# A change to a kernel

A Trainium2 kernel in raw Bass. Each change is traced through the code before it is run; then its result is given, and at the end why.

## The inputs

From the reference program:

~~~python
D_MODEL = 1024
BATCH = 1
SEQ = 512
DEPTH = 2
N_A_LAYERS = DEPTH // 2
N_B_LAYERS = DEPTH - N_A_LAYERS
SSM_EXPAND = 2
D_INNER = SSM_EXPAND * D_MODEL
SSM_HEAD_DIM = 64
SSM_HEADS = D_INNER // SSM_HEAD_DIM
SSM_GROUPS = 4
SSM_STATE = 128
CONV_WIDTH = 4
CHUNK = 256
CONV_DIM = D_INNER + 2 * SSM_GROUPS * SSM_STATE
SSM_IN_DIM = D_INNER + CONV_DIM + SSM_HEADS
MLA_HEADS = 16
QK_NOPE = 64
QK_ROPE = 32
V_HEAD = 64
Q_LORA = 384
KV_LORA = 256
ROPE_BASE = 10000.0
Q_BLOCK = 128
MLA_IN_DIM = Q_LORA + MLA_HEADS * V_HEAD
EPS = 1e-6
DEPTH_2 = 1
CHUNK_2 = 128
A_WIDTH = D_MODEL
A_HEADS = 8
A_HEAD_DIM = A_WIDTH // A_HEADS
B_WIDTH = D_MODEL
B_GROUPS = 16
B_GROUP_DIM = B_WIDTH // B_GROUPS
CONV_WIDTH_2 = 3
D_FF = ((8 * D_MODEL // 3 + 127) // 128) * 128
N_IN = 2 * A_WIDTH + 3 * B_WIDTH + 2 * D_MODEL
_drawn_inputs = setup_inputs
def setup_inputs(seed=0):
    out = dict(first_inputs(seed))
    for name, value in second_inputs(seed + 1).items():
        if name != "x":
            out[name + "_2"] = value
    return out
def setup_inputs(seed=0):
    import zlib
    import numpy as np
    out = dict(_drawn_inputs(seed))
    spreads = {}
    factors = {'g_pre': 3.906,
     'ssm_conv_b': 4.161,
     'ssm_g_out': 6.064,
     'kv_g_in': 8.0,
     'kv_g_latent': 8.0,
     'mla_g_q': 8.0,
     'g_final': 82.313,
     'sgu_norm_2': 100.375,
     'sgu_b_2': 92.041,
     'ffn2_norm_2': 20.116,
     'ssm_D': 2.926,
     'ffn1_norm_2': 8.0,
     'mix_norm_2': 3.879,
     'conv_w_2': 3.138,
     'w_proj_b_2': 3.172}
    for name, (base, spread) in spreads.items():
        noise = np.random.default_rng([zlib.crc32(name.encode()), seed]).standard_normal(out[name].shape)
        drawn = base * np.exp(spread * noise) if base else spread * noise
        out[name] = __import__('jax').numpy.asarray(drawn.astype(out[name].dtype))
    for name, factor in factors.items():
        out[name] = (out[name] * factor).astype(out[name].dtype)
    return out
~~~

## The kernel

This version passes the check below. Parts that the changes do not touch are left out, as marked.

~~~python
from collections import defaultdict
from contextlib import ExitStack
import numpy as np
import concourse.bass as bass
from concourse import mybir
F32 = mybir.dt.float32
F32R = mybir.dt.float32r
BF16 = mybir.dt.bfloat16
I32 = mybir.dt.int32
ACT = mybir.ActivationFunctionType
ALU = mybir.AluOpType
AX = mybir.AxisListType
D = 1024
S = 512
KT = D // 128
EPS = 1e-6
# ... lines 17 to 19 left out
AHEAD = NS - 1
N_CONST = 17
EARLY = [32, 36, 16, 17, 18, 0, 1, 19, 2]
BIG = -3.0e38
SCALE = 96 ** -0.5
MAGIC = 12582912.0
PI = float(np.float32(np.pi)) - 2e-7
OFF = [0, 512, 896, 1152]
# ... lines 28 to 33 stand in the diff
        ("sgu_norm", 8), ("conv_w2", 24), ("ffn2_norm", 8), ("final_norm", 8), ("dt_bias", 1), ("A_log", 1),
        ("inv", 1), ("sign", 1)]
def vec_columns():
    at, out = 0, {}
    for name, n in VECS:
        out[name] = (at, n)
        at += n
# ... lines 41 to 157 left out
    tile(19, [(5, ("spread", 1)), (7, ("tok", 0))])
# ... lines 159 to 190 left out
class Sem:
# ... lines 192 to 194 left out
    def next(self):
        self.n += 1
        return self.h, self.n
# ... lines 198 to 201 left out
    def up(self):
        self.n += 1
        return self.h
class Waits:
    def __init__(self, engine):
        self.engine = engine
        self.met = {}
    def wait_ge(self, sem, value):
        if self.met.get(sem.name, 0) < value:
            self.met[sem.name] = value
            self.engine.wait_ge(sem, value)
class Banks:
    def __init__(self):
        self.bank, self.full, self.empty, self.before, self.top = {}, {}, {}, {}, {}
    def place(self, key, bank, full, empty):
        self.bank[key], self.full[key], self.empty[key] = bank, full, empty
        self.before[key] = self.top.get(bank)
        self.top[bank] = key
class Ring:
    def __init__(self, ids):
        self.ids, self.at = ids, 0
    def next(self):
        b = self.ids[self.at % len(self.ids)]
        self.at += 1
        return b
class Squares:
# ... lines 228 to 230 left out
    def add(self, key):
# ... lines 232 to 244 left out
def build_in(nc, dr, out, top):
    def sem(name):
        return top.enter_context(nc.semaphore(name))
# ... lines 248 to 256 left out
    H = sb("H", [128, KT, S])
    SQ = [sb(f"SQ{i}", [128, S]) for i in range(2)]
    ACC = sb("ACC", [128, S])
    TB = sb("TB", [128, S])
    RS = sb("RS", [128, S])
    cols, nv = vec_columns()
    vec = sb("vec", [128, nv])
    ident = sb("ident", [128, 128])
    ones = sb("ones", [128, 128])
    identb = sb("identb", [128, 128], BF16)
    mneg = sb("mneg", [128, 128], BF16)
    SV, SS, RN, RQ, RT, RP, GV, GW, GN = [sb(n, [128, 4]) for n in ("SV", "SS", "RN", "RQ", "RT", "RP", "GV", "GW",
                                                                     "GN")]
    gain2 = sb("gain2", [128, KT])
    PB = [top.enter_context(nc.psum_tensor(f"pb{i}", [128, S], F32)) for i in range(8)]
# ... lines 272 to 280 left out
    before = low("before", [128, 128], F32, ph2)
# ... lines 282 to 343 left out
    def col(name, i=0):
        at = cols[name][0] + i
        return vec[:, at:at + 1]
    s_raw = [sem(f"s_raw{i}") for i in range(NR)]
    s_x = [sem(f"s_x{i}") for i in range(KT)]
    s_dw = sem("s_dw")
    s_vec, s_pos, s_bias, s_ws, s_out = sem("s_vec"), sem("s_pos"), sem("s_bias"), sem("s_ws"), sem("s_out")
    s_hi, s_lo, s_unit = sem("s_hi"), sem("s_lo"), sem("s_unit")
    s_xhi, s_xlo = sem("s_xhi"), sem("s_xlo")
    s_res = sem("s_res")
    s_sq, s_fold, s_sums, s_sv = sem("s_sq"), sem("s_fold"), sem("s_sums"), sem("s_sv")
    s_groot, s_root, s_spread, s_rs, s_vroot = [sem("s_" + n) for n in ("groot", "root", "spread", "rs", "vroot")]
    s_const, s_warm = sem("s_const"), sem("s_warm")
    s_xsq, s_xall = sem("s_xsq"), sem("s_xall")
    a_step, v_step, g_step = Chain(sem("s_act_step")), Chain(sem("s_dve_step")), Chain(sem("s_pool_step"))
    s_dww, s_dtraw, s_dtev, s_dtabs, s_dtexp, s_dt = [sem("s_dt" + n) for n in ("w", "raw", "ev", "abs", "exp", "")]
    s_nega, s_cum, s_prior, s_pv = sem("s_nega"), sem("s_cum"), sem("s_prior"), sem("s_pv")
    s_cm, s_hq, s_chh, s_chl = sem("s_cm"), sem("s_hq"), sem("s_chh"), sem("s_chl")
    s_flip, s_nct, s_cmt = sem("s_flip"), sem("s_nct"), sem("s_cmt")
    s_u, s_conv, s_silu = sem("s_u"), sem("s_conv"), sem("s_silu")
    s_mix, s_cb, s_tok, s_xd = sem("s_mix"), sem("s_cb"), sem("s_tok"), sem("s_xd")
    s_dec, s_ll, s_mul, s_y, s_yn = sem("s_dec"), sem("s_ll"), sem("s_mul"), sem("s_y"), sem("s_yn")
    s_zed, s_zsilu, s_zg, s_ynorm = sem("s_zed"), sem("s_zsilu"), sem("s_zg"), sem("s_ynorm")
    s_yhi, s_ylo = sem("s_yhi"), sem("s_ylo")
    s_rotarg, s_sin, s_rot = sem("s_rotarg"), sem("s_sin"), sem("s_rot")
    s_craw, s_kr, s_krope, s_ckhi, s_cklo = [sem("s_" + n) for n in ("craw", "kr", "krope", "ckhi", "cklo")]
    s_cqhi, s_cqlo = sem("s_cqhi"), sem("s_cqlo")
    s_rk, s_tq, s_sg, s_sgs, s_v, s_vt = sem("s_rk"), sem("s_tq"), sem("s_sg"), sem("s_sgs"), sem("s_v"), sem("s_vt")
    s_qp, s_qe, s_qt, s_kh = sem("s_qp"), sem("s_qe"), sem("s_qt"), sem("s_kh")
    s_sc, s_low, s_exp, s_tot = sem("s_sc"), sem("s_low"), sem("s_exp"), sem("s_tot")
    s_pwd, s_pwa, s_turn, s_pt = sem("s_pwd"), sem("s_pwa"), sem("s_turn"), sem("s_pt")
    s_val, s_ot, s_gain, s_mlo = sem("s_val"), sem("s_ot"), sem("s_gain"), sem("s_mlo")
    s_hn, s_ga, s_gs, s_up, s_hg, s_hhi, s_hlo = [sem("s_" + n) for n in ("hn", "ga", "gs", "up", "hg", "hhi", "hlo")]
    s_vg, s_vsq, s_vgn, s_ug, s_ugg = [sem("s_" + n) for n in ("vg", "vsq", "vgn", "ug", "ugg")]
# ... lines 378 to 383 stand in the diff
    POOL_LO = range(unit["qa", 0], unit["qb", 3] + 1)
    DVE_HI = range(unit["qa", 0], unit["mla_out", 1] + 1)
    steps, last_gates, tail = ssm_steps()
    convs = [x[1] for x in steps if x[0] == "conv"]
    conv_no = {n: i for i, n in enumerate(convs)}
    spreads = {n: i for i, n in enumerate(("x", "g0", "g1", "g2", "g3", "kv", "ck", "cq", "both", "first", "mix", "f2",
                                           "fin0", "fin1"))}
    sums_no = {n: i + 1 for i, n in enumerate(("x", "g0", "g1", "g2", "g3", "kv", "ck", "cq", "m1", "m2", "mx", "f2",
                                               "fin0", "fin1"))}
    rooted = {n: (s_root, i + 1) for i, n in enumerate(("x", "kv", "first", "both", "mx", "f2", "fin0", "fin1"))}
    rooted.update({n: (s_groot, i + 1) for i, n in enumerate(("g0", "g1", "g2", "g3", "ck", "cq"))})
    rooted["mix"] = rooted["mx"]
    root_of = {"both": RQ, "ck": RT, **{n: GN for n in ("g0", "g1", "g2", "g3", "cq")}}
    taken = {n: i + 1 for i, n in enumerate(("x", "g0", "g1", "g2", "g3", "kv", "ck", "cq", "m", "m2", "mx", "f2", "fin0",
# ... lines 398 to 402 left out
    sizes = {"g0": 4, "g1": 4, "g2": 4, "g3": 4, "kv": 8, "ck": 2, "cq": 3, "m1": 8, "m2": 8, "mx": 8, "f2": 8,
             "fin": 7}
# ... lines 405 to 415 left out
    bk = Banks()
    ring, tring, cring = Ring([4, 5, 0, 1, 7, 6, 0, 3, 0]), Ring([2, 3]), Ring([4, 5])
    for what, n, *more in steps:
        if what == "tile":
            if n == 2:
                tring = Ring([2, 7])
            if n == 33:
                ring = Ring([1, 0])
# ... lines 424 to 462 left out
    ring = Ring([0, 1, 2, 4])
# ... lines 464 to 468 left out
    ring = Ring([4, 5, 6, 0, 1])
# ... lines 470 to 497 left out
    ring = Ring([7, 1, 0])
    place_project(-1)
    ring = Ring([7, 1])
    for h in range(18):
        if h == 1:
            ring = Ring([0, 1])
# ... lines 504 to 521 left out
    ring = Ring([4, 5, 6, 1, 2])
    for n in range(3, 8):
        bk.place(("mo", n), ring.next(), whole("mla_out", n), (s_res, 8 + n + 1))
    def place_ffn(f):
        ring = Ring([0, 1, 2, 4, 5, 6, 7] if f == 0 else [1, 2, 4, 5, 6, 7, 0])
        name = f"ffn{f + 1}"
        for j in range(2 * FT):
            up, t = j % 2, j // 2
            bk.place((name, up, t), ring.next(), whole(name + "_in", FT * up + t),
                     (s_up if up else s_ga, FT * f + t + 1))
            if f == 0 and j == 1:
                bk.place("sum m", 3, (s_sums, sums_no["m2"]), (s_sv, taken["m2"]))
            if f == 0 and j == READY[0]:
                bk.place("spread both", 3, (s_spread, spreads["both"] + 1), (s_rs, 3))
            if f == 0 and j == READY[0] + 2:
                bk.place("spread first", 3, (s_spread, spreads["first"] + 1), (s_hn, 8))
            if f == 1 and j == 0:
                bk.place("sum f2", 3, (s_sums, sums_no["f2"]), (s_sv, taken["f2"]))
            if f == 1 and j == READY[1]:
                bk.place("spread f2", 3, (s_spread, spreads["f2"] + 1), (s_rs, 5))
        for c in range(KT if f == 0 else KT - 1):
            bk.place((name, 2, c), ring.next(), whole(name + "_out", 3 * c + 2), (s_res, 16 * (f + 1) + c + 1))
        if f == 1:
            for p in range(2):
# ... lines 546 to 552 stand in the diff
            bk.place(("vg", hf, i), ((4, 5, 6, 7), (0, 1, 2, 4))[hf][i], whole("mix_v", 4 * hf + 3),
                     (s_vg, 4 * hf + i + 1))
        if hf == 0:
            bk.place("sum mx", 3, (s_sums, sums_no["mx"]), (s_sv, taken["mx"]))
        else:
            bk.place("spread mix", 3, (s_spread, spreads["mix"] + 1), (s_rs, 4))
    ring, mring = Ring([5, 6, 7]), Ring([0, 1, 2, 4])
    for j in range(10):
        if j < 8:
            bk.place(("ug", j), ring.next(), whole("mix_in", j), (s_ug, j + 1))
        if j >= 2:
            bk.place(("mt", j - 2), mring.next(), (s_mt, j - 1), (s_g1, j - 1))
    ring = Ring([0, 1, 2, 4, 5, 6, 7])
    for j in range(8):
        bk.place(("c1", j), ring.next(), whole("mix_in", 16 + j), (s_c1, j + 1))
        bk.place(("mid", j), ring.next(), whole("mix_in", 24 + j), (s_mid, j + 1))
        bk.place(("cw", j), ring.next(), whole("mix_in", 8 + j), (s_cwx, j + 1))
    for j in range(8):
        for p in range(2):
            bk.place(("e", j, p), ring.next(), whole("mix_in", 32 + 8 * p + j), (s_e, 2 * j + p + 1))
            bk.place(("proj", j, p), ring.next(), whole(("proj_a", "proj_b")[p], j), (s_proj, 2 * j + p + 1))
# ... lines 574 to 584 left out
    def _(e):
        w = Waits(e)
        e.dma_start(H[:, 0, :], dr["x"][0]).then_inc(s_x[0], 16)
        for j in range(len(seq)):
# ... lines 589 to 592 left out
            if j == 0:
                for t in range(1, KT):
                    e.dma_start(H[:, t, :], dr["x"][t]).then_inc(s_x[t], 16)
            if j == unit["ffn1_out", 23] + AHEAD + NR:
                w.wait_ge(*whole("ffn1_out", 23))
                w.wait_ge(s_xlo, tile_x(5, 7))
                w.wait_ge(s_sq, sq.square["mx", 7])
                e.dma_start(BB[:, :], dr["sgu_b"]).then_inc(s_bias, 16)
# ... lines 601 to 610 stand in the diff
        w = Waits(e)
        n_unit = [0]
        def take(name, n):
            j = unit[name, n]
            assert j == n_unit[0]
            n_unit[0] += 1
            w.wait_ge(s_lo, j + 1)
            return wr[j % NS], wl[j % NS]
        def opened(key):
            old = bk.before[key]
            if old is not None:
                w.wait_ge(*bk.empty[old])
            return PB[bk.bank[key]]
# ... lines 624 to 627 left out
        def sums(key, at=0, bank=None):
            b = "sum " + (key if bank is None else bank)
            o = opened(b) if at == 0 else PB[bk.bank[b]]
# ... lines 631 to 639 left out
        def spread(key):
# ... lines 641 to 645 left out
            m.then_inc(s_spread, 1)
# ... lines 647 to 657 left out
        def ssm_side(what, *m):
# ... lines 659 to 667 left out
            elif what == "flip":
# ... lines 669 to 672 left out
                e.transpose(o[:, 128:256], CM[:, :], ident[:, :]).then_inc(s_flip, 1)
# ... lines 674 to 751 left out
        def latents():
# ... lines 753 to 777 left out
            for hf in range(2):
                for i in range(4):
# ... lines 780 to 782 left out
                    tk = slice(128 * i, 128 * i + 128)
# ... lines 784 to 824 left out
        def turn_most(h):
            w.wait_ge(s_pwd, h + 1)
            w.wait_ge(s_pwa, h + 1)
            turn(opened(("pt", h, 0)), h, 0, 0).then_inc(s_turn, 1)
# ... lines 829 to 831 left out
        def turn_rest(h):
            turn(opened(("pt", h, 2)), h, 2, 0).then_inc(s_turn, 1)
# ... lines 834 to 885 left out
        def ffn(f):
            name = f"ffn{f + 1}"
            def side(j):
# ... lines 889 to 891 left out
                if f == 0 and j == READY[0]:
                    spread("both")
                if f == 0 and j == READY[0] + 2:
                    spread("first")
                if f == 1 and j == 0:
                    sums("f2")
                if f == 1 and j == READY[1]:
                    spread("f2")
# ... lines 900 to 902 left out
            for c in range(KT if f == 0 else KT - 1):
                o = opened((name, 2, c))
                for n in range(3):
                    r, l = take(name + "_out", 3 * c + n)
                    for k in range(8 if n < 2 else 6):
                        t = 8 * n + k
                        w.wait_ge(s_hlo, FT * f + t + 1)
# ... lines 910 to 923 stand in the diff
            w.wait_ge(*rooted[f"fin{p}"])
            for i in (2 * p, 2 * p + 1):
                m = e.transpose(o[:, 128 * i:128 * i + 128], RN[:, i:i + 1].to_broadcast([128, 128]), ident[:, :])
            m.then_inc(s_spread, 1)
        def last_tile():
            parts = []
            for p in range(2):
# ... lines 931 to 938 stand in the diff
                        parts.append(take("ffn2_out", 21 + t // 8))
                    r, l = parts[t // 8]
                    w.wait_ge(s_hlo, FT + t + 1)
                    s = slice(128 * (t % 8), 128 * (t % 8) + 128)
                    m = three(o[:, tk], r[:, s], l[:, s], HRS[1][:, t, tk], HLS[1][:, t, tk], t == 0, t == FT - 1)
                m.then_inc(s_last, 1)
            last_sums(1)
            last_spread(1)
        def second_mixer():
            for hf in range(2):
                for k in range(4):
                    r, l = take("mix_v", 4 * hf + k)
                    for t in (2 * k, 2 * k + 1):
                        c = slice(512 * (t % 2), 512 * (t % 2) + 512)
                        if t == 6 and hf == 0:
                            sums("mx")
                        if t == 6 and hf == 1:
                            spread("mix")
                        w.wait_ge(s_xlo, tile_x(5, t))
                        for i in range(4):
                            o = opened(("vg", hf, i)) if t == 0 else PB[bk.bank["vg", hf, i]]
                            tk = slice(128 * i, 128 * i + 128)
# ... lines 961 to 998 left out
    def _(e):
# ... lines 1000 to 1002 left out
        def hi():
# ... lines 1004 to 1011 left out
            e.activation(wr[j % NS][:, 0:width(j)], raw[j % NR][:, 0:width(j)], ACT.Copy).then_inc(s_hi, 1)
        def square(key, src, gain=1.0):
            i = sq.slot.get(key)
            if i is None:
                e.activation(accs[key[0]][:, :], src, ACT.Square, scale=gain).then_inc(s_sq, 1)
# ... lines 1017 to 1019 left out
            e.activation(SQ[i][:, :], src, ACT.Square, scale=gain).then_inc(s_sq, 1)
        def x_hi(t, src, gain):
            if gain is None:
                e.activation(XR[:, t, :], src, ACT.Copy).then_inc(s_xhi, 1)
            else:
                e.activation(XR[:, t, :], src, ACT.Copy, scale=gain).then_inc(s_xhi, 1)
# ... lines 1026 to 1038 left out
        def side(what, *m):
            if what == "prior":
                w.wait_ge(s_cm, 1)
                e.activation(HQ[:, :], CM[:, :], ACT.Copy).then_inc(s_hq, 1)
# ... lines 1043 to 1046 left out
            elif what == "flip":
                w.wait_ge(*bk.full["flip"])
                e.activation(CMT[:, :, :].rearrange("p a b -> p (a b)"), PB[3][:, 128:256], ACT.Copy).then_inc(c.up(), 1)
# ... lines 1050 to 1052 left out
                e.activation(DTT[:, :, :].rearrange("p a b -> p (a b)"), PB[3][:, 0:128], ACT.Copy).then_inc(s_nct, 1)
        def decays(q):
            for h in (2 * q, 2 * q + 1):
                v = LL[q % 2][:, h % 2, :]
                o = PB[bk.bank["decay", h]]
                w.wait_ge(*bk.full["decay", h])
# ... lines 1059 to 1071 left out
                e.activation(diag, diag, ACT.Exp, scale=-1.0).then_inc(s_ll, 1)
        def y_hi(t):
            w.wait_ge(s_ynorm, t + 1)
            e.activation(YR[:, t, :], YN[:, t, :], ACT.Copy).then_inc(s_yhi, 1)
        def after_residual(stage, n, session, st, gain):
            w.wait_ge(s_res, 8 * stage + n + 1)
# ... lines 1078 to 1080 left out
        def first_mixer():
            done = False
            for what, n, *more in steps:
# ... lines 1084 to 1091 left out
                elif what == "dt" and n == 1:
                    w.wait_ge(s_dtabs, 1)
                    e.activation(T1[:, :], T1[:, :], ACT.Exp, scale=-1.0).then_inc(s_dtexp, 1)
# ... lines 1095 to 1131 left out
        def latents():
# ... lines 1133 to 1143 left out
            for i, n in enumerate(MLA_ORDER):
                hi()
                if i == 0:
                    for t in range(2):
                        w.wait_ge(s_craw, t + 1)
                        w.wait_ge(s_rot, 1)
                        e.activation(CK[:, 0, t, :], craw[t], ACT.Copy, scale=col("kv_g_latent", t)).then_inc(s_ckhi, 1)
                        square(("ck", t), craw[t])
                if n < 3:
                    w.wait_ge(s_craw, 3 + n)
                    e.activation(CQ[:, 0, n, :], craw[2 + n], ACT.Copy, scale=col("g_q", n)).then_inc(s_cqhi, 1)
# ... lines 1155 to 1159 left out
            for hf in range(2):
                hi()
                for i in range(4):
                    w.wait_ge(*bk.full["v", hf, i])
                    w.wait_ge(s_groot, 5)
                    e.activation(VT[:, i, 512 * hf:512 * hf + 512], PB[bk.bank["v", hf, i]][:, :], ACT.Copy,
                                 scale=RT[:, i:i + 1]).then_inc(s_vt, 1)
        def turned(h, piece, b, c0, c1):
# ... lines 1168 to 1170 left out
            e.activation(PT[h % 2][:, c0:c1], PB[b][:, 0:c1 - c0], ACT.Copy).then_inc(s_pt, 1)
        def attention():
            hi()
            hi()
            for h in range(18):
# ... lines 1176 to 1186 left out
                if h < 16:
# ... lines 1188 to 1191 left out
                    for i, b, at in ((3, 2, 0), (2, 3, 0), (0, 3, 384), (1, 4, 0)):
                        n = 128 * (i + 1)
                        e.activation(pp[:, POFF[i]:POFF[i] + n], PB[b][:, at:at + n], ACT.Exp, bias=sm[:, 1, i:i + 1],
                                     scale=SCALE, accum_out=sm[:, 2, i:i + 1]).then_inc(s_exp, 1)
# ... lines 1196 to 1202 left out
            for n in range(6):
                hi()
                w.wait_ge(s_res, 8 + n + 1)
# ... lines 1206 to 1208 left out
            w.wait_ge(s_res, 15)
# ... lines 1210 to 1212 left out
            w.wait_ge(s_res, 16)
# ... lines 1214 to 1218 left out
        def ffn(f, gain):
            for j in range(2 * FT):
                hi()
                for i in ffn_turn(f, j):
# ... lines 1223 to 1226 left out
                    else:
                        w.wait_ge(s_hg, FT * f + t + 1)
                        e.activation(HRS[f][:, t, :], UPS[f][t % 2][:, :], ACT.Copy).then_inc(s_hhi, 1)
# ... lines 1230 to 1234 left out
        def second_mixer():
            for hf in range(2):
                for k in range(4 + hf):
                    hi()
                for i in range(4):
                    part = VG[:, i, 512 * hf:512 * hf + 512]
                    w.wait_ge(*bk.full["vg", hf, i])
                    w.wait_ge(*rooted["mx"])
                    e.activation(part, PB[bk.bank["vg", hf, i]][:, :], ACT.Gelu_apprx_tanh,
                                 scale=RN[:, i:i + 1]).then_inc(s_vg, 1)
                    w.wait_ge(s_vg, 4 * hf + i + 1)
                    e.activation(SQ[i % 2][:, :], part, ACT.Square, accum_out=vs[:, i, hf:hf + 1]).then_inc(s_vsq, 1)
            for j in range(10):
                if 1 <= j < 8:
                    hi()
                if j >= 2:
                    i = (j - 2) % 3
                    w.wait_ge(s_gu, j - 1)
                    e.activation(YA[:, 0, j - 2, :], G1[i][:, :], ACT.Copy).then_inc(s_yahi, 1)
# ... lines 1254 to 1256 left out
            for j in range(8):
# ... lines 1258 to 1260 left out
                e.activation(YB[:, 0, j, :], CW[j % 2][:, :], ACT.Copy).then_inc(s_ybhi, 1)
            for j in range(8):
# ... lines 1263 to 1269 left out
                e.activation(MG[:, 0, j, :], CW[j % 2][:, :], ACT.Copy).then_inc(s_mghi, 1)
# ... lines 1271 to 1276 left out
        e.activation(RQ[:, :], RQ[:, :], ACT.Square)
        w.wait_ge(s_vec, 16)
        for t in range(KT):
            w.wait_ge(s_x[t], 16)
            x_hi(t, H[:, t, :], col("g_pre0", t))
            if t == 0:
                hi()
        for t in range(KT):
            if t == 2:
                hi()
            e.activation(xsq[t], H[:, t, :], ACT.Square).then_inc(s_xsq, 1)
        hi()
        e.activation(negA[:, :], col("A_log"), ACT.Exp).then_inc(c.up(), 1)
        first_mixer()
        latents()
        attention()
# ... lines 1293 to 1305 stand in the diff
        c = v_step
        n_lo = [0]
        def lo():
            j = n_lo[0]
            n_lo[0] += 1
            if j >= len(seq):
                return
            if j in DVE_HI:
# ... lines 1314 to 1323 left out
        def fold(*key):
# ... lines 1325 to 1329 left out
            e.tensor_tensor(acc[:, :], acc[:, :], SQ[i][:, :], ALU.add).then_inc(s_fold, 1)
# ... lines 1331 to 1340 left out
        def newton(dst, done, k=slice(0, 4)):
            e.tensor_scalar(dst[:, k].bitcast(I32), SV[:, k].bitcast(I32), -0.5, float(0x5F3759DF), ALU.mult,
                            ALU.add).then_inc(c.up(), 1)
            for i in range(3):
                w.wait_ge(c.h, c.n)
                e.scalar_tensor_tensor(out=SS[:, k], in0=dst[:, k], scalar=1.0, in1=dst[:, k], op0=ALU.mult,
                                       op1=ALU.mult).then_inc(c.up(), 1)
                w.wait_ge(c.h, c.n)
                e.scalar_tensor_tensor(out=SS[:, k], in0=SS[:, k], scalar=-0.5, in1=SV[:, k], op0=ALU.mult,
                                       op1=ALU.mult).then_inc(c.up(), 1)
                w.wait_ge(c.h, c.n)
                m = e.scalar_tensor_tensor(out=dst[:, k], in0=SS[:, k], scalar=1.5, in1=dst[:, k], op0=ALU.add,
                                           op1=ALU.mult)
                m.then_inc(done if i == 2 and done is not None else c.up(), 1)
        def root(key, n=D):
            w.wait_ge(*bk.full["sum " + key])
            e.tensor_scalar(SV[:, :], PB[3][:, 0:4], 1.0 / n, EPS, ALU.mult, ALU.add).then_inc(s_sv, 1)
            w.wait_ge(s_sv, taken[key])
            newton(RN, s_root)
        def row_scale(key):
            b = bk.bank["spread " + key]
            w.wait_ge(*bk.full["spread " + key])
            e.tensor_copy(RS[:, :], PB[b][:, :]).then_inc(s_rs, 1)
        def sum_of(key, n):
            w.wait_ge(*bk.full["sum " + key])
            if key != "g0":
                w.wait_ge(s_groot, rooted[key][1] - 1)
            e.tensor_scalar(GV[:, :], PB[bk.bank["sum " + key]][:, 0:4], 1.0 / n, EPS, ALU.mult, ALU.add).then_inc(s_sv, 1)
        def softplus():
            b = PB[bk.bank["dt"]]
            w.wait_ge(*bk.full["dt"])
# ... lines 1372 to 1377 left out
            e.tensor_scalar(DT[:, :], DT[:, :], col("dt_bias"), None, ALU.add).then_inc(c.up(), 1)
# ... lines 1379 to 1381 left out
        def softplus_end():
            w.wait_ge(s_dtexp, 1)
            e.tensor_scalar(T2[:, :], T1[:, :], 2.0, None, ALU.add).then_inc(c.up(), 1)
            w.wait_ge(c.h, c.n)
            e.reciprocal(T3[:, :], T2[:, :]).then_inc(c.up(), 1)
# ... lines 1387 to 1401 left out
            e.scalar_tensor_tensor(out=DT[:, :], in0=T3[:, :], scalar=2.0, in1=DT[:, :], op0=ALU.mult,
                                   op1=ALU.add).then_inc(s_dt, 1)
# ... lines 1404 to 1407 left out
            e.tensor_tensor_scan(CM[:, :], T2[:, :], T1[:, :], 0.0, ALU.mult, ALU.add).then_inc(s_cum, 1)
# ... lines 1409 to 1416 left out
        def side(what, *m):
# ... lines 1418 to 1421 left out
            elif what == "prior":
                w.wait_ge(*bk.full["prior"])
                e.tensor_copy(prior[:, :], PB[3][:, 0:1]).then_inc(s_pv, 1)
                w.wait_ge(s_pv, 1)
                e.tensor_scalar(CM[:, :], CM[:, :], prior[:, 0:1], None, ALU.add).then_inc(s_cm, 1)
# ... lines 1427 to 1433 left out
            elif what == "mix":
                g, k = m
                n = S - 128 * k
                w.wait_ge(*bk.full["mix", g, k])
                e.tensor_tensor(CB[g % 2][:, OFF[k]:OFF[k] + n], PB[bk.bank["mix", g, k]][:, 0:n], tri[:, 0:n],
                                ALU.mult).then_inc(s_cb, 1)
            elif what == "tok":
                t = m[0]
                j, h = t % 4, 2 * t
                w.wait_ge(*bk.full["tok", t])
# ... lines 1444 to 1446 left out
                e.tensor_tensor(XD[:, :, j, :].rearrange("p s (a d) -> p s a d", a=2),
                                PB[bk.bank["tok", t]][:, :].rearrange("p (s a d) -> p s a d", s=4, a=2),
                                DTT[:, :, h:h + 2].unsqueeze(3).to_broadcast([128, 4, 2, 64]), ALU.mult).then_inc(s_xd, 1)
# ... lines 1450 to 1453 left out
            elif what == "gscale":
                key = f"spread g{m[0]}"
                w.wait_ge(*bk.full[key])
                for t in range(4 * m[0], 4 * m[0] + 4):
                    e.scalar_tensor_tensor(out=YN[:, t, :], in0=YN[:, t, :], scalar=col("g_out", t),
                                           in1=PB[bk.bank[key]][:, :], op0=ALU.mult, op1=ALU.mult).then_inc(s_ynorm, 1)
        def evict(n):
            w.wait_ge(*bk.full["p", n])
# ... lines 1462 to 1464 left out
        def conv(n):
# ... lines 1466 to 1472 left out
            e.tensor_scalar(cv, u[:, 0:S], col("conv_w", 4 * ch), col("conv_b", ch), ALU.mult, ALU.add).then_inc(c.up(), 1)
# ... lines 1474 to 1747 left out
        def ffn_side(f, j):
# ... lines 1749 to 1751 left out
            if f == 0 and j == 1:
# ... lines 1753 to 1765 left out
                e.tensor_tensor(RQ[:, :], RQ[:, :], RN[:, :], ALU.mult).then_inc(s_root, 1)
            if f == 0 and j == READY[0]:
                row_scale("both")
            if f == 0 and READY[0] + 2 <= j < READY[0] + 6:
                w.wait_ge(*bk.full["spread first"])
# ... lines 1771 to 1778 left out
        def ffn(f, gain):
            name = f"ffn{f + 1}"
            for j in range(2 * FT):
                lo()
                ffn_side(f, j)
                for i in ffn_turn(f, j):
# ... lines 1785 to 1787 left out
                    w.wait_ge(*bk.full[name, up, t])
                    w.wait_ge(s_rs, 3 if f == 0 else 5)
                    if not up:
                        e.tensor_tensor(ga, o[:, :], RS[:, :], ALU.mult).then_inc(s_ga, 1)
                        continue
                    e.tensor_tensor(hu, o[:, :], RS[:, :], ALU.mult).then_inc(s_up, 1)
# ... lines 1794 to 1805 left out
        def second_mixer():
# ... lines 1807 to 1817 left out
            e.tensor_tensor(vr[:, :], vs[:, :, 0], vs[:, :, 1], ALU.add).then_inc(c.up(), 1)
            w.wait_ge(c.h, c.n)
            e.tensor_scalar(SV[:, :], vr[:, :], 1.0 / D, EPS, ALU.mult, ALU.add).then_inc(c.up(), 1)
# ... lines 1821 to 1826 left out
            for j in range(10):
                if 1 <= j < 8:
                    lo()
                if j >= 2:
# ... lines 1831 to 1833 left out
                    w.wait_ge(*bk.full["mt", k])
                    w.wait_ge(s_bias, 16)
                    e.scalar_tensor_tensor(out=g1[:, :].rearrange("p (c q) -> p c q", c=4),
                                           in0=o[:, :].rearrange("p (c q) -> p c q", c=4), scalar=col("sgu_norm", k),
                                           in1=BB[:, 128 * k:128 * k + 128].unsqueeze(1).to_broadcast([128, 4, 128]),
                                           op0=ALU.mult, op1=ALU.add).then_inc(s_g1, 1)
# ... lines 1840 to 1844 left out
                if j < 8:
                    w.wait_ge(*bk.full["ug", j])
                    w.wait_ge(s_rs, 4)
                    e.tensor_tensor(UG[:, j, :], PB[bk.bank["ug", j]][:, :], RS[:, :], ALU.mult).then_inc(s_ug, 1)
# ... lines 1849 to 1853 left out
            for j in range(8):
# ... lines 1855 to 1857 left out
                w.wait_ge(*bk.full["c1", j])
                e.tensor_tensor(C1[:, :], PB[bk.bank["c1", j]][:, :], RS[:, :], ALU.mult).then_inc(s_c1, 1)
                lo()
                w.wait_ge(s_c1, j + 1)
                w.wait_ge(*bk.full["mid", j])
                e.tensor_tensor(mid, PB[bk.bank["mid", j]][:, :], C1[:, :], ALU.mult).then_inc(s_mid, 1)
                w.wait_ge(s_mid, j + 1)
                e.tensor_tensor(mid, mid, RS[:, :], ALU.mult).then_inc(c.up(), 1)
                w.wait_ge(c.h, c.n)
                e.tensor_scalar(cw, TP[i][:, 0:S], col("conv_w2", 3 * j), None, ALU.mult).then_inc(c.up(), 1)
                for k in (1, 2):
                    w.wait_ge(c.h, c.n)
                    e.scalar_tensor_tensor(out=cw, in0=TP[i][:, k:k + S], scalar=col("conv_w2", 3 * j + k), in1=cw,
                                           op0=ALU.mult, op1=ALU.add).then_inc(c.up(), 1)
                lo()
                w.wait_ge(c.h, c.n)
                e.tensor_tensor(cw, cw, RS[:, :], ALU.mult).then_inc(c.up(), 1)
                w.wait_ge(c.h, c.n)
                w.wait_ge(*bk.full["cw", j])
                e.tensor_tensor(cw, cw, PB[bk.bank["cw", j]][:, :], ALU.mult).then_inc(s_cwx, 1)
                w.wait_ge(s_ybhi, j + 1)
                e.tensor_tensor(YB[:, 1, j, :], cw, YB[:, 0, j, :].bitcast(F32), ALU.subtract).then_inc(s_yblo, 1)
            for j in range(8):
                for p in range(2):
# ... lines 1882 to 1884 left out
                    w.wait_ge(*bk.full["e", j, p])
                    e.tensor_tensor(x, PB[bk.bank["e", j, p]][:, :], RS[:, :], ALU.mult).then_inc(s_e, 1)
                    lo()
                    w.wait_ge(*bk.full["proj", j, p])
                    w.wait_ge(s_es, i)
                    e.tensor_tensor(x, x, PB[bk.bank["proj", j, p]][:, :], ALU.mult).then_inc(s_proj, 1)
                m = CW[j % 2][:, :]
                w.wait_ge(s_proj, 2 * j + 2)
                e.tensor_tensor(m, m, TP[j % 2][:, 0:S], ALU.add).then_inc(s_mg, 1)
# ... lines 1894 to 1909 left out
        e.tensor_tensor(DW[:, :, :], DW[:, :, :], vec[:, g:g + KT].unsqueeze(2).to_broadcast([128, KT, 32]),
                        ALU.mult).then_inc(s_dww, 1)
        lo()
        for t in range(1, KT):
# ... lines 1914 to 1916 left out
            e.tensor_tensor(ACC[:, :], ACC[:, :], xsq[t], ALU.add).then_inc(s_xall if t == KT - 1 else c.up(), 1)
# ... lines 1918 to 1922 left out
        attention()
        ffn(0, "mix_norm")
        second_mixer()
        ffn(1, None)
        fold("fin", 6)
        def last_residual(p):
            tk = slice(256 * p, 256 * p + 256)
# ... lines 1930 to 1954 stand in the diff
        c = g_step
        e.memset(ident[:, :], 0.0).then_inc(s_const, 1)
        e.memset(ones[:, :], 1.0).then_inc(s_const, 1)
        w.wait_ge(s_const, 2)
        e.affine_select(out=ident[:, :], in_=ident[:, :], compare_op=ALU.not_equal, fill=1.0, base=0,
                        pattern=[[-1, 128]], channel_multiplier=1).then_inc(s_const, 1)
        e.memset(tri[:, :], 1.0).then_inc(s_const, 1)
# ... lines 1962 to 1971 left out
        for i, d in enumerate((32, 64, 96)):
# ... lines 1973 to 1986 left out
        for key, dst in (("g0", GN), ("g1", GN), ("g2", GN), ("g3", GN), ("ck", RT), ("cq", GN)):
            w.wait_ge(s_sv, taken[key])
            if key in ("g1", "g2", "g3"):
                w.wait_ge(s_spread, spreads[key])
            e.tensor_scalar(dst[:, :].bitcast(I32), GV[:, :].bitcast(I32), -0.5, float(0x5F3759DF), ALU.mult,
                            ALU.add).then_inc(c.up(), 1)
            for i in range(3):
                w.wait_ge(c.h, c.n)
                e.tensor_tensor(GW[:, :], dst[:, :], dst[:, :], ALU.mult).then_inc(c.up(), 1)
                mul(GW, GW, GV)
                w.wait_ge(c.h, c.n)
                e.tensor_scalar(GW[:, :], GW[:, :], -0.5, 1.5, ALU.mult, ALU.add).then_inc(c.up(), 1)
                w.wait_ge(c.h, c.n)
                e.tensor_tensor(dst[:, :], dst[:, :], GW[:, :], ALU.mult).then_inc(s_groot if i == 2 else c.up(), 1)
        for j in POOL_LO:
            w.wait_ge(s_lo, j)
# ... lines 2003 to 2008 stand in the diff
    return np.ascontiguousarray(w.transpose(2, 1, 0, 3)).reshape(w.shape[2], 128, k * 128)
def rows_of(w, width):
    k = w.shape[0] // 256
    w = w.reshape(k, 2, 128, w.shape[1] // width, width)
    return np.ascontiguousarray(w.transpose(3, 0, 2, 1, 4)).reshape(-1, 128, 2 * width)
def lay_out(inputs):
    z = {n: np.asarray(a) for n, a in inputs.items()}
# ... lines 2016 to 2027 left out
    up = z["kv_w_up"].reshape(256, 16, 128)
# ... lines 2029 to 2096 left out
~~~

## The check

Each version is built for the chip and then run in the instruction-level simulator with its race detector on. The run must end, and the outputs must be finite and agree with the reference within bounds. A version can fail by a data race, a semaphore race, a deadlock, NaN or inf, wrong values, a read of memory that it has not written, or a refusal by the build. The simulator fills memory that was never written with NaN and refuses most reads of bytes that still belong to an earlier tile.

## Change 1, to the kernel above

~~~diff
--- before.py
+++ after.py
@@ -28,6 +28,7 @@
 POFF = [0, 128, 384, 768]
 TOFF = [0, 512, 1024, 896]
 READY = [3, 1]
+POOL_OUT = [0, 1]
 MLA_ORDER = [3, 4, 5, 6, 0, 1, 2, 7, 8, 9, 10]
 VECS = [("g_pre0", 8), ("g_pre1", 8), ("conv_w", 96), ("conv_b", 24), ("ssm_D", 16), ("g_out", 16),
         ("kv_g_in", 8), ("kv_g_latent", 2), ("g_q", 3), ("g_final", 8), ("ffn1_norm", 8), ("mix_norm", 8),
@@ -378,6 +379,8 @@
     s_mt, s_g1, s_gu, s_yahi, s_yalo = [sem("s_" + n) for n in ("mt", "g1", "gu", "yahi", "yalo")]
     s_c1, s_mid, s_cwx, s_ybhi, s_yblo = [sem("s_" + n) for n in ("c1", "mid", "cwx", "ybhi", "yblo")]
     s_e, s_es, s_proj, s_mg, s_mghi, s_mglo = [sem("s_" + n) for n in ("e", "es", "proj", "mg", "mghi", "mglo")]
+    s_lastroot = sem("s_lastroot")
+    s_presum, s_prescale, s_lastrow, s_poolfin = sem("s_presum"), sem("s_prescale"), sem("s_lastrow"), sem("s_poolfin")
     s_last, s_lastsq, s_fin = sem("s_last"), sem("s_lastsq"), sem("s_fin")
     seq = unit_order()
     unit = {name: i for i, name in enumerate(seq)}
@@ -546,7 +549,7 @@
                 bk.place(("last", p), ring.next(), (s_last, p + 1), (s_res, 40 + p))
                 b = 3 if p == 0 else ring.next()
                 bk.place(("sum", p), b, (s_sums, sums_no[f"fin{p}"]), (s_sv, taken[f"fin{p}"]))
-                bk.place(("spread", p), b, (s_spread, spreads[f"fin{p}"] + 1), (s_fin, 8 * p + 8))
+                bk.place(("spread", p), b, (s_spread, spreads[f"fin{p}"] + 1), (s_fin, KT))
     place_ffn(0)
     for hf in range(2):
         for i in range(4):
@@ -601,10 +604,9 @@
                 e.dma_start(WS[:, :, :], dr["sgu_w"]).then_inc(s_ws, 16)
         for p in range(2):
             tk = slice(256 * p, 256 * p + 256)
-            for n in range(KT):
-                if p == 0 or n % 2 == 0:
-                    w.wait_ge(s_fin, 8 * p + n + 1)
-                    e.dma_start(out[n][:, tk], H[:, n, tk]).then_inc(s_out, 16)
+            for n in range(KT) if p == 0 else range(2, KT, 2):
+                w.wait_ge(s_fin, n + 1 if p == 0 else KT + n - len(POOL_OUT) + 1)
+                e.dma_start(out[n][:, tk], H[:, n, tk]).then_inc(s_out, 16)
         w.wait_ge(s_out, 32 * KT)
     @block.tensor
     def _(e):
@@ -910,14 +912,17 @@
                         s = slice(128 * k, 128 * k + 128)
                         m = three(o[:, :], r[:, s], l[:, s], HRS[f][:, t, :], HLS[f][:, t, :], t == 0, t == FT - 1)
                     m.then_inc(s_unit, 1)
-        def last_sums(p):
+        def early_sums(p):
             o = opened(("sum", p))
             w.wait_ge(s_fold, sq.folded["fin", 6])
+            for i in (2 * p, 2 * p + 1):
+                m = e.matmul(o[:, 4 + i:5 + i], ACC[:, 128 * i:128 * i + 128], ones[:, 0:1], start=True, stop=True)
+            m.then_inc(s_presum, 1)
+        def last_sums(p):
+            o = PB[bk.bank["sum", p]]
             w.wait_ge(s_lastsq, p + 1)
             for i in (2 * p, 2 * p + 1):
-                tk = slice(128 * i, 128 * i + 128)
-                e.matmul(o[:, i:i + 1], ACC[:, tk], ones[:, 0:1], start=True, stop=False)
-                m = e.matmul(o[:, i:i + 1], TB[:, tk], ones[:, 0:1], start=False, stop=True)
+                m = e.matmul(o[:, i:i + 1], TB[:, 128 * i:128 * i + 128], ones[:, 0:1], start=True, stop=True)
             m.then_inc(s_sums, 1)
         def last_spread(p):
             o = opened(("spread", p))
@@ -931,8 +936,12 @@
                 o = opened(("last", p))
                 tk = slice(256 * p, 256 * p + 256)
                 for t in range(FT):
+                    if p == 0 and t == 17:
+                        early_sums(0)
                     if p == 1 and t == 7:
                         last_sums(0)
+                    if p == 1 and t == 19:
+                        early_sums(1)
                     if p == 1 and t == 17:
                         last_spread(0)
                     if p == 0 and t % 8 == 0:
@@ -1293,13 +1302,21 @@
         ffn(0, "mix_norm")
         second_mixer()
         ffn(1, None)
-        for p in range(2):
-            tk = slice(256 * p, 256 * p + 256)
-            w.wait_ge(s_res, 40 + p)
-            e.activation(TB[:, tk], H[:, 7, tk], ACT.Square).then_inc(s_lastsq, 1)
-        for n in range(1, KT, 2):
-            w.wait_ge(s_fin, 8 + n + 1)
-            e.dma_start(out[n][:, 256:512], H[:, n, 256:512]).then_inc(s_out, 16)
+        def last_root(p):
+            k = slice(2 * p, 2 * p + 2)
+            w.wait_ge(s_sv, taken[f"fin{p}"])
+            e.activation(SS[:, k], SV[:, k], ACT.Sqrt).then_inc(s_lastroot, 1)
+        last_root(0)
+        tk = slice(256, 512)
+        for n in POOL_OUT:
+            w.wait_ge(s_fin, n + 1)
+            e.activation(H[:, n, tk], H[:, n, tk], ACT.Copy, scale=col("final_norm", n)).then_inc(s_prescale, 1)
+        last_root(1)
+        w.wait_ge(*bk.full["spread", 1])
+        e.activation(RS[:, tk], PB[bk.bank["spread", 1]][:, tk], ACT.Copy).then_inc(s_lastrow, 1)
+        for n in range(3, KT, 2):
+            w.wait_ge(s_fin, KT + n - len(POOL_OUT) + 1)
+            e.dma_start(out[n][:, tk], H[:, n, tk]).then_inc(s_out, 16)
     @block.vector
     def _(e):
         w = Waits(e)
@@ -1930,25 +1947,45 @@
             w.wait_ge(*bk.full["last", p])
             e.scalar_tensor_tensor(out=H[:, 7, tk], in0=PB[bk.bank["last", p]][:, tk], scalar=0.5, in1=H[:, 7, tk],
                                    op0=ALU.mult, op1=ALU.add).then_inc(s_res, 1)
+            w.wait_ge(s_res, 40 + p)
+            e.tensor_tensor(TB[:, tk], H[:, 7, tk], H[:, 7, tk], ALU.mult).then_inc(s_lastsq, 1)
+        def early_sum(p):
+            k = slice(2 * p, 2 * p + 2)
+            w.wait_ge(s_presum, p + 1)
+            e.tensor_scalar(RT[:, k], PB[bk.bank["sum", p]][:, 4 + 2 * p:6 + 2 * p], 1.0 / D, EPS, ALU.mult,
+                            ALU.add).then_inc(c.up(), 1)
+            w.wait_ge(c.h, c.n)
         def last_root(p):
             k = slice(2 * p, 2 * p + 2)
             w.wait_ge(*bk.full["sum", p])
-            e.tensor_scalar(SV[:, k], PB[bk.bank["sum", p]][:, k], 1.0 / D, EPS, ALU.mult, ALU.add).then_inc(s_sv, 1)
-            w.wait_ge(s_sv, taken[f"fin{p}"])
-            newton(RN, s_root, k)
+            e.scalar_tensor_tensor(out=SV[:, k], in0=PB[bk.bank["sum", p]][:, k], scalar=1.0 / D, in1=RT[:, k],
+                                   op0=ALU.mult, op1=ALU.add).then_inc(s_sv, 1)
+            w.wait_ge(s_lastroot, p + 1)
+            e.reciprocal(RN[:, k], SS[:, k]).then_inc(c.up(), 1)
+            w.wait_ge(c.h, c.n)
+            e.scalar_tensor_tensor(out=SS[:, k], in0=RN[:, k], scalar=1.0, in1=RN[:, k], op0=ALU.mult,
+                                   op1=ALU.mult).then_inc(c.up(), 1)
+            w.wait_ge(c.h, c.n)
+            e.scalar_tensor_tensor(out=SS[:, k], in0=SS[:, k], scalar=-0.5, in1=SV[:, k], op0=ALU.mult,
+                                   op1=ALU.mult).then_inc(c.up(), 1)
+            w.wait_ge(c.h, c.n)
+            e.scalar_tensor_tensor(out=RN[:, k], in0=SS[:, k], scalar=1.5, in1=RN[:, k], op0=ALU.add,
+                                   op1=ALU.mult).then_inc(s_root, 1)
         def last_scale(p, tiles):
             tk = slice(256 * p, 256 * p + 256)
             w.wait_ge(*bk.full["spread", p])
             for n in tiles:
                 e.scalar_tensor_tensor(out=H[:, n, tk], in0=H[:, n, tk], scalar=col("final_norm", n),
                                        in1=PB[bk.bank["spread", p]][:, tk], op0=ALU.mult, op1=ALU.mult).then_inc(s_fin, 1)
+        early_sum(0)
         last_residual(0)
         last_root(0)
-        last_scale(0, range(5))
+        last_scale(0, range(4))
+        early_sum(1)
         last_residual(1)
-        last_scale(0, range(5, KT))
+        last_scale(0, range(4, KT))
         last_root(1)
-        last_scale(1, range(KT))
+        last_scale(1, range(len(POOL_OUT), KT))
     @block.gpsimd
     def _(e):
         w = Waits(e)
@@ -2003,6 +2040,13 @@
             w.wait_ge(s_hi, j + 1)
             e.tensor_tensor(wl[j % NS][:, 0:width(j)], raw[j % NR][:, 0:width(j)],
                             wr[j % NS][:, 0:width(j)].bitcast(F32), ALU.subtract).then_inc(s_lo, 1)
+        w.wait_ge(s_prescale, len(POOL_OUT))
+        w.wait_ge(s_lastrow, 1)
+        for i, n in enumerate(POOL_OUT):
+            e.tensor_tensor(H[:, n, 256:512], H[:, n, 256:512], RS[:, 256:512], ALU.mult).then_inc(s_poolfin, 1)
+        for i, n in enumerate(POOL_OUT):
+            w.wait_ge(s_poolfin, i + 1)
+            e.dma_start(out[n][:, 256:512], H[:, n, 256:512]).then_inc(s_out, 16)
 def lhs_tiles(w, cols):
     k = w.shape[0] // 128
     w = w[:, cols].reshape(k, 128, -1, 128)
~~~

### Trace

1. Hunks in order.
- `POOL_OUT = [0, 1]`: tiles 0 and 1 of the second half go to GpSimd.
- Five new semaphores: `s_lastroot`, `s_presum`, `s_prescale`, `s_lastrow`, `s_poolfin`.
- The empty mark of ("spread", p) becomes `(s_fin, KT)`.
- Sync stores: p=0 tiles 0..7, p=1 tiles 2, 4, 6, with new `s_fin` counts.
- PE: `early_sums` writes columns 4+i of the sum bank from `ACC`; `last_sums` writes columns i from `TB` and no longer calls `opened`.
- PE: `early_sums(0)` at p=0, t=17; `early_sums(1)` at p=1, t=19.
- ACT: Square removed; Sqrt `SV`→`SS`, prescale of `H[:, 0:2, 256:512]`, copy of the spread-1 bank to `RS`, stores of tiles 3, 5, 7.
- DVE: square into `TB`, `early_sum` into `RT`, a new `last_root`, a new tail order.
- Pool: multiplies by `RS`, stores tiles 0 and 1.

2. Counts. DVE raises `s_fin` 4 + 4 + 6 = 14 times. For p=1, tile n ends at 8+n−2+1: n=2→9, 4→11, 6→13 on sync; 3→10, 5→12, 7→14 on ACT. These match `last_scale(1, range(2, 8))`. Stores: 8 + 3 + 3 + 2 = 16, times 16 = 256 = `32 * KT`. The counts agree.

3. Banks. For f=1 the ring is [1,2,4,5,6,7,0]. `D_FF` = 2816, FT = 22, so 44 + 7 = 51 placements precede, and 51 mod 7 = 2. ("last",0) takes bank 4, ("sum",0) and ("spread",0) bank 3, ("last",1) bank 5, ("sum",1) and ("spread",1) bank 6. Nothing printed is placed after a spread, so the changed empty mark has no waiter here.

4. Is there a cycle in the tail? PE order: early_sums(0), `s_last` 1, last_sums(0) at t=7, last_spread(0) at t=17, early_sums(1) at t=19, `s_last` 2, last_sums(1), last_spread(1). DVE `early_sum(0)` needs `s_presum` 1, which needs `fold("fin", 6)`, earlier on DVE. `last_residual(0)` needs `s_last` 1. `last_root(0)` needs the sums, then ACT's Sqrt, which waits only on `s_sv`. `last_scale(0, range(4))` needs spread 0, which needs `s_root`. `early_sum(1)` needs `s_presum` 2; PE opens bank 6 against an FFN-out residual long finished. ACT's prescale needs `s_fin` 2, raised before `last_root(1)`. The rest repeats for p=1. No wait points backward.

5. Accumulation flags. Every new matmul has `start=True, stop=True` on one column. The Trainium skill, page "PSUM — Partial Sum Buffer", states that a first matmul clears written bits over the bank and leaves the data. Columns 4..7 keep their values, and nothing accumulates onto them.

6. Does `last_sums`, without `opened`, write the bank while DVE reads columns 4+? PE waits `w.wait_ge(s_lastsq, p + 1)`. That increment sits on the `TB` square, issued after `early_sum(p)`, which ends in `w.wait_ge(c.h, c.n)`. The read is complete first. `last_spread(p)` opens against `(s_sv, taken[f"fin{p}"])`, raised by the read of columns k. Both handovers are closed.

7. Values. `RT` = ΣACC/D + EPS, and `SV` = ΣTB/D + `RT`, the old quantity. Columns read: p=0 4:6, p=1 6:8; written 4+i for i = 0,1 and 2,3. `RN` = 1/sqrt(SV) followed by one Newton step, which squares the relative error of the table's square root. Pool computes H·`final_norm`·`RS`, the same product as `last_scale`. `s_root` still rises once per `last_root`.

8. `SS` across engines. ACT writes `SS[:, k]` after `s_sv`; DVE reads after `s_lastroot` and rewrites `SS` after the reciprocal's chain wait. Earlier `newton` writes of `SS` ended with waits before DVE raised `s_sv`. `RT`'s earlier readers are ACT's `s_vt` copies in `latents`, many dependent phases back. `TB` halves are disjoint by p; its writer moves to DVE behind `w.wait_ge(s_res, 40 + p)`. Earlier users of `TB` are left out.

9. ACT's prescale writes `H[:, n, 256:512]`, n = 0, 1, after `s_fin` n+1. DVE's scales and the stores of p=0 touch columns 0:256 only. The FFN residual into tile n and its fold precede `fold("fin", 6)` on DVE, hence `s_fin`. The squares of those tiles are on ACT's own queue, in lines left out. Pool reads after `s_prescale` 2, and its stores wait on `s_poolfin`.

10. `RS[:, 256:512]`: DVE's last printed reads are the FFN gate products, long before `s_sv` for fin1, on which ACT waits in `last_root(1)`. Pool reads after `s_lastrow`. Pool operands are all fp32 SBUF, legal for GpSimd; ACT may read PSUM. The Pool DMA shares `s_out` with the sync and ACT DMAs, and the only printed wait is for the total 256. The Trainium skill does not say whether a software-queue DMA may share that semaphore, so this point stays open.

11. Who touches bank 6 once spread 1 is full? ACT:
`w.wait_ge(*bk.full["spread", 1])` then `e.activation(RS[:, tk], PB[bk.bank["spread", 1]][:, tk], ACT.Copy).then_inc(s_lastrow, 1)`.
DVE, in `last_scale(1, range(2, 8))`: `w.wait_ge(*bk.full["spread", p])` then six instructions with `in1=PB[bk.bank["spread", p]][:, tk]`.
Both are released by the same increment of `s_spread` on the last transpose. Does anything order the two? DVE never waits on `s_lastrow`; only Pool does. ACT's last waits before the copy are `s_fin` 2, `s_sv` and `s_spread`; its `s_fin` waits of 10, 12, 14 come after the copy. So ScalarE and VectorE read bank 6, columns 256:512, all 128 partitions, with no semaphore between them. The Trainium skill, page "PSUM — Partial Sum Buffer", states that two engines on one bank × quadrant at once raise a collision error, a ScalarE read with a VectorE read included, and that colliding readers mostly get wrong data. Before the change only DVE read this bank. This is an unordered bank conflict.

12. The same question for the other banks of the tail: bank 3 is read only by DVE in the changed code, and banks 4 and 5 only by `last_residual`. ACT's Sqrt reads SBUF. No second conflict.

13. Weighing. Counts, wait graph, flags and values hold. The read of bank 6 by ACT and DVE is unordered on every schedule, as both leave on one increment, and it is the first fault met in the run. A build objection to the Pool store on `s_out` would come earlier but rests on no stated rule. The doubt is whether the detector flags two reads of one bank; if not, the version passes, since the simulated values agree. The forecast is a data race by PSUM bank conflict.

Verdict before the run: it fails with a data race (chance of passing: 27 in 100).

### Result

The version failed with a data race.

~~~text
PsumBankConflict: PSUM bank conflict (core 0): Activation READ(pb6) and the earlier DVE READ(pb6) both use PSUM bank 6, partitions 0-31, and nothing orders them: the earlier instruction is DVE instruction #1502 and engine Activation is only synchronized with DVE instructions through #1496.
Prior Instruction I-15594 : DVE TensorScalarPtr out=[dt.float32@H_set+3840:[[4096, 128], [1, 256]]] in=[dt.float32@H_set+3840:[[4096, 128], [1, 256]], dt.float32@vec_set+252:[[257, 128], [1, 1]], dt.float32@pb6_set+256:[[512, 128], [1, 256]]] op0=AluOpType.mult reverse0=False op1=AluOpType.mult reverse1=False apply_transpose=False is_tensor_scalar_addr=False is_scalar_tensor_tensor=True is_tensor_tensor_scan=False negate_second_output=False  update:S[s_fin]++1
Current Instruction I-12239 : ACT Activation wait:S[s_spread]>=14 out=[dt.float32@RS_set+256:[[512, 128], [1, 256]]] in=[dt.float32@pb6_set+256:[[512, 128], [1, 256]], 0, 1, 0] func=ActivationFunctionType.Copy  update:S[s_lastrow]++1
~~~

## Trying a fix

Step 11 found this fault. `s_spread` 14 releases both readers of pb6: DVE #1502 is the first scale of `last_scale(1, range(2, 8))`, writing tile 2, and the Activation instruction is the `RS` copy. The repair can order them; DVE waiting for `s_lastrow` does.

~~~diff
--- before.py
+++ after.py
@@ -1986,4 +1986,5 @@
         last_scale(0, range(4, KT))
         last_root(1)
+        w.wait_ge(s_lastrow, 1)
         last_scale(1, range(len(POOL_OUT), KT))
     @block.gpsimd
~~~

All six DVE reads of pb6 now follow the completed copy. No cycle arises: the copy needs `s_fin` 2, `s_sv` and `s_spread` 14, all reachable from DVE work before this wait. No count changes. The remaining doubt is the Pool tail, which may not have been checked before the stop, chiefly its DMAs raising `s_out` beside those of sync and ACT. The final wait counts all 256, so a pass is likely. Chance of passing: 86 in 100.

The patched version stopped with an error in the simulator.

~~~text
RuntimeError: Attempt to update semaphore #117 s_out in software dma but it must start at 0 and instead its value is 144
~~~

### A second try, on top of the first

The first try ordered the `RS` copy against DVE's scales; no bank conflict is reported now, and a second fault shows. The message says a software DMA tried to update `s_out`, which must start at 0 for it, at 144. The change set this off: its last Pool loop stores tiles 0 and 1 with `.then_inc(s_out, 16)`, whereas the other printed raisers of `s_out` are sync and ACT. 144 is 9 × 16, so nine earlier stores had been counted, out of the 14 that sync and ACT issue. A repair can keep software DMAs off that counter. A separate semaphore, added to the final wait, would also do. Issuing the two stores from sync, once `s_poolfin` reaches 2, needs no further semaphore and keeps Pool's multiplies.

~~~diff
--- before.py
+++ after.py
@@ -608,4 +608,7 @@
                 w.wait_ge(s_fin, n + 1 if p == 0 else KT + n - len(POOL_OUT) + 1)
                 e.dma_start(out[n][:, tk], H[:, n, tk]).then_inc(s_out, 16)
+        w.wait_ge(s_poolfin, len(POOL_OUT))
+        for n in POOL_OUT:
+            e.dma_start(out[n][:, 256:512], H[:, n, 256:512]).then_inc(s_out, 16)
         w.wait_ge(s_out, 32 * KT)
     @block.tensor
@@ -2046,7 +2049,4 @@
         for i, n in enumerate(POOL_OUT):
             e.tensor_tensor(H[:, n, 256:512], H[:, n, 256:512], RS[:, 256:512], ALU.mult).then_inc(s_poolfin, 1)
-        for i, n in enumerate(POOL_OUT):
-            w.wait_ge(s_poolfin, i + 1)
-            e.dma_start(out[n][:, 256:512], H[:, n, 256:512]).then_inc(s_out, 16)
 def lhs_tiles(w, cols):
     k = w.shape[0] // 128
~~~

No software DMA raises `s_out` any longer. Stores are 8 + 3 + 2 on sync and 3 on ACT, 16 in all, so the final wait for 256 still holds. Pool's multiplies wait directly on ACT alone, and nothing before sync's final wait waits for a store on `s_out`, so the new wait closes no cycle, and both tiles are finished before their stores read them. What remains is a value error in the new tail, such as the single Newton step, which looks accurate enough. Chance of passing: 90 in 100.

The patched version passed the check.

The run confirms both repairs together (not run on a chip). The wait on `s_lastrow` cures the bank conflict but gives up the overlap of ACT's copy with DVE's scales. The stores from sync remove the software DMA from `s_out` and give up Pool issuing them; a semaphore of its own is untested. The first try's "writing tile 2" is false: `H_set+3840` is 7·512 + 256, tile 7, the last of the six scales.

## Why change 1 failed

Two engines must not use one PSUM bank and quadrant at once, reads included: the rule from the page that step 11 names. On a chip the two reads can collide and return wrong data (not run). Before the change DVE was the only printed reader of this spread bank.

The second fault breaks a rule of the Trainium skill, page "DMA: Bandwidth & Descriptors": a DMA's semaphore is dedicated and must be 0 at its first DMA use. The simulator enforced it for the software DMA. Before the change only sync and ACT raised `s_out` in the printed lines.

The trace in hindsight. Step 11 decided the first fault, and step 3's bank count matches the message's `pb6`. The result settles step 13's doubt: the detector does flag two reads of one bank. Step 10 was wrong that the skill leaves the Pool stores on `s_out` open, and step 13 that an objection to them rests on no stated rule; the rule quoted above does exist, and the first try's run stopped on it in the simulator, not in the build. So step 13's "if not, the version passes" was wrong too. Step 2's total of 256 was right but could not show this. The patched version passed, which bears out the values of step 7 within the check's bounds. Steps 8 and 9 rested on left-out lines for earlier users of `TB` and for the squares of tiles 0 and 1. Step 8's list of earlier readers of `RT` was incomplete: Pool's printed root loop also reads it, as `dst` for `ck`; no fault came of it.

To carry over. When a change lets ScalarE read a PSUM result that VectorE already reads, check whether both wait only on the producer's increment. Two reads of one bank and quadrant by different engines need an order between them, or separate banks or quadrants. When a change moves a store to GpSimd, check also that its semaphore is still 0 at the first software DMA.
